# Opening loads of layer 0: transposed activations, first-norm gains and the first weight block regrouped into four combined DMAs, with the opening ScalarE, VectorE and TensorE order rearranged to match

A Trainium2 kernel in raw Bass, reviewed for correctness before it was run.

## The reference

~~~python
import jax, jax.numpy as jnp
from jax import lax
import numpy as np
D_MODEL = 1024
BATCH = 1
SEQ = 256
DEPTH = 2
HEAD_DIM = 64
MOBA_HEADS = 8
SWA_HEADS = 8
SWA_KV_HEADS = 2
MOBA_WIDTH = MOBA_HEADS * HEAD_DIM
SWA_WIDTH = SWA_HEADS * HEAD_DIM
SWA_KV_WIDTH = SWA_KV_HEADS * HEAD_DIM
MIX_WIDTH = MOBA_WIDTH + SWA_WIDTH
IN_WIDTH = 3 * MOBA_WIDTH + SWA_WIDTH + 2 * SWA_KV_WIDTH
MOBA_BLOCK = 256
MOBA_TOPK = 3
MOBA_Q_CHUNK = 32
SWA_WINDOW = 128
D_FF = -(-8 * D_MODEL // (3 * 256)) * 256
ROPE_THETA = 10000.0
EPS = 1e-6
NEG_INF = -1e30
SPLIT_OFFSETS = [MOBA_WIDTH, 2 * MOBA_WIDTH, 3 * MOBA_WIDTH,
                 3 * MOBA_WIDTH + SWA_WIDTH, 3 * MOBA_WIDTH + SWA_WIDTH + SWA_KV_WIDTH]
kernel_name = "hymba_moba_swa_sink_sandwich_trunk"
def rms_norm(x, g):
    xf = x.astype(jnp.float32)
    y = xf * lax.rsqrt(jnp.mean(xf * xf, axis=-1, keepdims=True) + EPS)
    return (y * g.astype(jnp.float32)).astype(x.dtype)
def rope_tables(seq):
    inv = 1.0 / (ROPE_THETA ** (jnp.arange(0, HEAD_DIM, 2, dtype=jnp.float32) / HEAD_DIM))
    ang = jnp.arange(seq, dtype=jnp.float32)[:, None] * inv[None, :]
    return jnp.cos(ang), jnp.sin(ang)
def apply_rope(x, cos, sin):
    x1, x2 = jnp.split(x.astype(jnp.float32), 2, axis=-1)
    c = cos[None, :, None, :]
    s = sin[None, :, None, :]
    return jnp.concatenate([x1 * c - x2 * s, x2 * c + x1 * s], axis=-1).astype(x.dtype)
def moba_attention(q, k, v):
    b, s, h, d = q.shape
    nb = -(-s // MOBA_BLOCK)
    pad = nb * MOBA_BLOCK - s
    scale = d ** -0.5
    qh = jnp.transpose(q, (0, 2, 1, 3))
    def to_blocks(a):
        a = jnp.pad(jnp.transpose(a, (0, 2, 1, 3)), ((0, 0), (0, 0), (0, pad), (0, 0)))
        return a.reshape(b, h, nb, MOBA_BLOCK, d)
    kb, vb = to_blocks(k), to_blocks(v)
    k_mean = jnp.mean(kb.astype(jnp.float32), axis=3)
    q_blk = jnp.arange(s) // MOBA_BLOCK
    gate = jnp.einsum('bhtd,bhnd->bhtn', qh.astype(jnp.float32), k_mean)
    fully_past = jnp.arange(nb)[None, :] < q_blk[:, None]
    gate = jnp.where(fully_past, gate, -jnp.inf)
    n_sel = min(MOBA_TOPK, nb)
    _, sel = lax.top_k(gate, n_sel)
    nc = s // MOBA_Q_CHUNK
    def to_chunks(a):
        a = a.reshape(a.shape[:2] + (nc, MOBA_Q_CHUNK) + a.shape[3:])
        return jnp.moveaxis(a, 2, 0)
    bi = jnp.arange(b)[:, None, None, None]
    hi = jnp.arange(h)[None, :, None, None]
    def chunk_fn(args):
        qc, selc, ci = args
        t = ci * MOBA_Q_CHUNK + jnp.arange(MOBA_Q_CHUNK)
        blk = t[0] // MOBA_BLOCK
        ks = kb[bi, hi, selc]
        vs = vb[bi, hi, selc]
        valid = jnp.arange(n_sel) < blk
        lp = jnp.einsum('bhcd,bhcjkd->bhcjk', qc, ks,
                        preferred_element_type=jnp.float32) * scale
        lp = jnp.where(valid[None, None, None, :, None], lp, NEG_INF)
        lp = lp.reshape(b, h, MOBA_Q_CHUNK, n_sel * MOBA_BLOCK)
        k_own = lax.dynamic_index_in_dim(kb, blk, axis=2, keepdims=False)
        v_own = lax.dynamic_index_in_dim(vb, blk, axis=2, keepdims=False)
        lo = jnp.einsum('bhcd,bhkd->bhck', qc, k_own,
                        preferred_element_type=jnp.float32) * scale
        kpos = blk * MOBA_BLOCK + jnp.arange(MOBA_BLOCK)
        lo = jnp.where(kpos[None, :] <= t[:, None], lo, NEG_INF)
        p = jax.nn.softmax(jnp.concatenate([lp, lo], axis=-1), axis=-1)
        pp = p[..., :n_sel * MOBA_BLOCK].reshape(b, h, MOBA_Q_CHUNK, n_sel, MOBA_BLOCK)
        po = p[..., n_sel * MOBA_BLOCK:]
        return (jnp.einsum('bhcjk,bhcjkd->bhcd', pp.astype(v.dtype), vs)
                + jnp.einsum('bhck,bhkd->bhcd', po.astype(v.dtype), v_own))
    o = lax.map(chunk_fn, (to_chunks(qh), to_chunks(sel), jnp.arange(nc)))
    o = jnp.moveaxis(o, 0, 2).reshape(b, h, s, d)
    return jnp.transpose(o, (0, 2, 1, 3))
def swa_sink_attention(q, k, v, sinks):
    b, s, hq, d = q.shape
    hkv = k.shape[2]
    g = hq // hkv
    w = SWA_WINDOW
    nblk = s // w
    scale = d ** -0.5
    qb = q.reshape(b, nblk, w, hkv, g, d)
    def band(a):
        ab = a.reshape(b, nblk, w, hkv, d)
        prev = jnp.pad(ab, ((0, 0), (1, 0), (0, 0), (0, 0), (0, 0)))[:, :-1]
        return jnp.concatenate([prev, ab], axis=2)
    kb, vb = band(k), band(v)
    logits = jnp.einsum('bnqhgd,bnphd->bhgnqp', qb, kb,
                        preferred_element_type=jnp.float32) * scale
    qpos = jnp.arange(nblk)[:, None, None] * w + jnp.arange(w)[None, :, None]
    kpos = jnp.arange(nblk)[:, None, None] * w - w + jnp.arange(2 * w)[None, None, :]
    diff = qpos - kpos
    mask = (diff >= 0) & (diff < w) & (kpos >= 0)
    logits = jnp.where(mask, logits, NEG_INF)
    sink = jnp.broadcast_to(sinks.astype(jnp.float32).reshape(hkv, g)[None, :, :, None, None, None],
                            logits.shape[:-1] + (1,))
    p = jax.nn.softmax(jnp.concatenate([logits, sink], axis=-1), axis=-1)[..., :-1]
    o = jnp.einsum('bhgnqp,bnphd->bnqhgd', p.astype(v.dtype), vb)
    return o.reshape(b, s, hq, d)
def hybrid_layer(x, cos, sin, w_in, b_in, w_out, g_attn_pre, g_attn_post, g_moba_out,
                 g_swa_out, sinks, g_ffn_pre, g_ffn_post, w_gate, w_up, w_down):
    b, s, _ = x.shape
    h = rms_norm(x, g_attn_pre)
    proj = jnp.einsum('bsd,de->bse', h, w_in) + b_in
    mq, mk, mv, sq, sk, sv = jnp.split(proj, SPLIT_OFFSETS, axis=-1)
    mq = apply_rope(mq.reshape(b, s, MOBA_HEADS, HEAD_DIM), cos, sin)
    mk = apply_rope(mk.reshape(b, s, MOBA_HEADS, HEAD_DIM), cos, sin)
    mv = mv.reshape(b, s, MOBA_HEADS, HEAD_DIM)
    sq = apply_rope(sq.reshape(b, s, SWA_HEADS, HEAD_DIM), cos, sin)
    sk = apply_rope(sk.reshape(b, s, SWA_KV_HEADS, HEAD_DIM), cos, sin)
    sv = sv.reshape(b, s, SWA_KV_HEADS, HEAD_DIM)
    mo = rms_norm(moba_attention(mq, mk, mv).reshape(b, s, MOBA_WIDTH), g_moba_out)
    so = rms_norm(swa_sink_attention(sq, sk, sv, sinks).reshape(b, s, SWA_WIDTH), g_swa_out)
    mix = jnp.concatenate([mo, so], axis=-1)
    x = x + rms_norm(jnp.einsum('bse,ed->bsd', mix, w_out), g_attn_post)
    h = rms_norm(x, g_ffn_pre)
    f = jax.nn.silu(jnp.einsum('bsd,df->bsf', h, w_gate)) * jnp.einsum('bsd,df->bsf', h, w_up)
    x = x + rms_norm(jnp.einsum('bsf,fd->bsd', f, w_down), g_ffn_post)
    return x
def setup_inputs(seed: int = 0) -> dict:
    key = jax.random.key(seed)
    ks = jax.random.split(key, 16)
    f32 = jnp.float32
    def nrm(k, shape, scale):
        return jax.random.normal(k, shape, f32) * scale
    def gain(k, width):
        return 1.0 + 0.05 * jax.random.normal(k, (DEPTH, width), f32)
    return {
        "x": jax.random.normal(ks[0], (BATCH, SEQ, D_MODEL), f32),
        "w_in": nrm(ks[1], (DEPTH, D_MODEL, IN_WIDTH), D_MODEL ** -0.5),
        "b_in": nrm(ks[2], (DEPTH, IN_WIDTH), 0.02),
        "w_out": nrm(ks[3], (DEPTH, MIX_WIDTH, D_MODEL), MIX_WIDTH ** -0.5),
        "g_attn_pre": gain(ks[4], D_MODEL),
        "g_attn_post": gain(ks[5], D_MODEL),
        "g_moba_out": gain(ks[6], MOBA_WIDTH),
        "g_swa_out": gain(ks[7], SWA_WIDTH),
        "attn_sinks": nrm(ks[8], (DEPTH, SWA_HEADS), 0.5),
        "g_ffn_pre": gain(ks[9], D_MODEL),
        "g_ffn_post": gain(ks[10], D_MODEL),
        "w_gate": nrm(ks[11], (DEPTH, D_MODEL, D_FF), D_MODEL ** -0.5),
        "w_up": nrm(ks[12], (DEPTH, D_MODEL, D_FF), D_MODEL ** -0.5),
        "w_down": nrm(ks[13], (DEPTH, D_FF, D_MODEL), D_FF ** -0.5),
    }
def reference(x, w_in, b_in, w_out, g_attn_pre, g_attn_post, g_moba_out, g_swa_out,
              attn_sinks, g_ffn_pre, g_ffn_post, w_gate, w_up, w_down):
    cos, sin = rope_tables(x.shape[1])
    for i in range(DEPTH):
        x = hybrid_layer(x, cos, sin, w_in[i], b_in[i], w_out[i], g_attn_pre[i], g_attn_post[i],
                         g_moba_out[i], g_swa_out[i], attn_sinks[i], g_ffn_pre[i], g_ffn_post[i],
                         w_gate[i], w_up[i], w_down[i])
    return x
_drawn_inputs = setup_inputs
def setup_inputs(seed=0):
    import zlib
    import numpy as np
    out = dict(_drawn_inputs(seed))
    spreads = {}
    factors = {'attn_sinks': 3.348}
    for name, (base, spread) in spreads.items():
        noise = np.random.default_rng([zlib.crc32(name.encode()), seed]).standard_normal(out[name].shape)
        drawn = base * np.exp(spread * noise) if base else spread * noise
        out[name] = __import__('jax').numpy.asarray(drawn.astype(out[name].dtype))
    for name, factor in factors.items():
        out[name] = (out[name] * factor).astype(out[name].dtype)
    return out
~~~

## The kernel before

This version passed the check below.

Parts that the change does not touch are left out, as marked.

~~~python
from contextlib import ExitStack
import concourse.bass as bass
from concourse import mybir
F32 = mybir.dt.float32
F32R = mybir.dt.float32r
BF16 = mybir.dt.bfloat16
ACT = mybir.ActivationFunctionType
ALU = mybir.AluOpType
AX = mybir.AxisListType
P = 128
D = 1024
T = 2
SEQ = P * T
HEAD = 64
HEADS = 8
GROUP = HEADS * HEAD
KV = 2 * HEAD
IN = 4 * GROUP + 2 * KV
FF = 2816
BANK = 512
SCALE = HEAD ** -0.5
EPS = 1e-6
NEG = -1e30
MOBA, SWA = 0, 1
BLOCK = 2048
BLOCKS = [("in", 0, 8, 3 * GROUP + GROUP, 256)]
for col in (3 * GROUP, GROUP, 0, 2 * GROUP):
    BLOCKS += [("in", k, 4, col, BANK) for k in (0, 4)]
FIRST_OUT = len(BLOCKS)
BLOCKS += [("out", k, 4, col, BANK) for k in (4, 0) for col in (0, BANK)]
FIRST_FFN = len(BLOCKS)
FFN_CHUNKS = -(-FF // BANK)
for c in range(FF // BANK):
    BLOCKS += [(m, k, 4, c * BANK, BANK) for m in ("gate", "up") for k in (0, 4)]
LAST = FFN_CHUNKS - 1
LAST_COLS = FF - LAST * BANK
BLOCKS += [("both", k, 4, LAST * BANK, BANK) for k in (0, 4)]
FIRST_DOWN = len(BLOCKS)
KF = FF // P
KF_OWN = 20
BLOCKS += [("down", k, 2, 0, D) for k in range(0, KF, 2)]
NB = len(BLOCKS)
PROJ_COLS = [(4 * GROUP, 256), (3 * GROUP, BANK), (GROUP, BANK), (0, BANK), (2 * GROUP, BANK)]
EARLY = {0: ((0, 2), (2, 4), (4, 6), (6, 8)), 1: ((0, 2), (2, 4))}
RAW = 3
SLOTS = 4
SKIP_AT = 38
# ... lines 48 to 66 left out
ROUNDS = [(0, (0, 1, 2, 3)), (1, (0, 1)), (1, (2, 3))]
# ... lines 68 to 80 left out
HOLDS = [[] for _ in range(8)]
# ... lines 82 to 101 left out
        for r in range(3 if g == SWA else 2):
            HOLDS[4 + j] += [("scores", g, r, j), ("pt", g, r, j)]
    HOLDS[4 + j].append(("ht", 1, j, 1))
HOLDS[6] += [("ht", 0, 0, 0), ("qk", 0, 0), ("qk", 1, 0), ("qk", 0, 1), ("qk", 1, 1), ("qk", 2, 0), ("qk", 2, 1),
             ("qk", 3, 0), ("qk", 3, 1), ("mix", SWA, 0), ("mix", SWA, 1), ("mix", MOBA, 0), ("mix", MOBA, 1),
             ("ht", 1, 0, 0)]
HOLDS[7] += [("ht", 0, 1, 0), ("proj", 0, 1), ("pv", SWA, 0), ("pv", SWA, 1), ("pv", MOBA, 0), ("pv", MOBA, 1), ("ht", 1, 1, 0)]
BANK_OF = {name: b for b in range(8) for name in HOLDS[b]}
def trunk(nc, x_in, b_in, g_attn_pre, g_attn_post, g_moba, g_swa, sinks_in,
          g_ffn_pre, g_ffn_post, w_blocks, cos_in, sin_in, xT_first_in, xT_second_in, out):
    depth = b_in.shape[0]
    with ExitStack() as ctx:
        def sb(name, shape, dt=F32):
            return ctx.enter_context(nc.sbuf_tensor(name, shape, dt))
        def sem(name):
            return ctx.enter_context(nc.semaphore(name))
        x = sb("x", [P, T, D])
        actT = {s: sb("actT_" + s, [P, D // P, SEQ], F32R) for s in "hl"}
        fT = {s: sb("fT_" + s, [P, KF_OWN, SEQ], F32R) for s in "hl"}
# ... lines 121 to 127 left out
        stage = work[:, 0, :]
        roped = {(ci, t): work[:, 1 + (T * ci + t - T) % 3, :] for ci in range(1, 4) for t in range(T)}
        probs, probsT = ({(g, r): work[:, (at - 4 if (g, r) == (MOBA, 2) else at):][:, 0:2, :]
                          for g in (SWA, MOBA) for r in range(3)} for at in (4, 6))
        o = [work[:, 8 + t, :] for t in range(T)]
        roped.update({(0, t): o[t][:, 0:KV] for t in range(T)})
        rope_tmp = work[:, 10, :]
        y = [work[:, 0:2, :], work[:, 4:6, :]]
        work_row = work[:].rearrange("p a n -> p (a n)")
        xT_row = [work_row[:, 4 * BANK - D // P:4 * BANK + D], work_row[:, 4 * BANK + D:4 * BANK + 2 * D]]
        xT = [work_row[:, 4 * BANK + t * D:4 * BANK + (t + 1) * D].rearrange("p (k n) -> p k n", n=P) for t in range(T)]
        gT = work_row[:, 4 * BANK - D // P:4 * BANK]
        still = work[:, 9, :].bitcast(BF16)
        silu = [work[:, 6 + t, :] for t in range(T)]
        f = [work[:, 8 + t, :] for t in range(T)]
        squares = [work[:, 2 + t, :] for t in range(T)]
        crossed = [work[:, 4 + t, :] for t in range(T)]
        v = {MOBA: sb("v_moba", [P, T, GROUP]), SWA: sb("v_swa", [P, T, KV])}
        qT = {g: sb(f"qT_{g}", [P, 4, SEQ]) for g in (MOBA, SWA)}
        kT = {MOBA: sb("kT_0", [P, 4, SEQ]), SWA: sb("kT_1", [P, 1, SEQ])}
        ident = sb("ident", [P, P])
# ... lines 149 to 156 left out
        norms = sb("norms", [P, 16])
        ss_x, rstd_x = norms[:, 0:2], norms[:, 2:4]
        ss_y, rstd_y = norms[:, 4:8].rearrange("p (t c) -> p t c", t=T), norms[:, 8:10]
        ss_o, rstd_o = norms[:, 10:12], norms[:, 12:14]
        constants = sb("constants", [P, 2])
        minus_half, eps = constants[:, 0:1], constants[:, 1:2]
        junk = [[silu[t].bitcast(BF16) for t in range(T)], [rope_tmp.bitcast(BF16)] * T]
        bank = [ctx.enter_context(nc.psum_tensor(f"bank{b}", [P, BANK], F32)) for b in range(8)]
        x_in_done = [sem(f"x_in_done{t}") for t in range(T)]
        xT_in_done = [sem(f"xT_in_done{t}") for t in range(T)]
        still_ready = sem("still_ready")
        part_in = {(b, p): sem(f"part_in{b}_{p}") for b in EARLY for p in range(len(EARLY[b]) - 1)}
        hiT_first = [sem(f"hiT_first{t}") for t in range(T)]
        loT_first = [sem(f"loT_first{t}") for t in range(T)]
        hi_part = {bp: sem("hi_part%d_%d" % bp) for bp in part_in}
        lo_part = {bp: sem("lo_part%d_%d" % bp) for bp in part_in}
        tables_in = sem("tables_in")
        bias_in = [sem(f"bias_in{n}") for n in range(2)]
        gain_ffn_in = sem("gain_ffn_in")
        sinks_loaded = sem("sinks_loaded")
        gain_a_in = sem("gain_a_in")
        gain_b_in = sem("gain_b_in")
        raw_in = [sem(f"raw_in{r}") for r in range(RAW)]
        places_free = sem("places_free")
        out_done = sem("out_done")
# ... lines 182 to 214 left out
        HELD = [Order(names) for names in HOLDS]
        RAW_IN = [Order([b for b in range(NB) if slot(b, RAW) == n]) for n in range(RAW)]
        USED = Order([b for b in range(NB) if not completes(b, T - 1)])
        tiles = [(ph, t) for ph in range(2) for t in range(T)]
        X_READY, ROWS, SQ_X, R_X, R_Y = (Order(tiles) for _ in range(5))
        SQ_Y = Order([(ph, t, c) for ph, t in tiles for c in range(2)])
        groups = [(SWA, 0), (SWA, 1), (MOBA, 0), (MOBA, 1)]
        O_READY, R_O, O_SCALED = (Order(groups) for _ in range(3))
        later = [(1, 1), (2, 0), (2, 1), (3, 0), (3, 1)]
        turns = [(0, 0), (1, 0), (0, 1)] + later
        def turned(L, key):
            return len(turns) * L + turns.index(key) + 1
        rounds = [(g, r) for g in (SWA, MOBA) for r in range(3)]
        MAX = Order([(g, r, j) for g, r in rounds for j in range(2)])
        PV = Order([(g, r, j) for g, r in rounds for j in range(2) if r == 1 or j == 0])
        SINK_ARG, SINK_EXP = Order([0, 1]), Order([0, 1])
        HIT = Order([("ht", 0, 0, 0), ("ht", 0, 0, 1), ("ht", 0, 1, 0), ("ht", 0, 1, 1), ("mix", SWA, 0),
                     ("mix", SWA, 1), ("mix", MOBA, 0), ("mix", MOBA, 1), ("ht", 1, 0, 0), ("ht", 1, 0, 1),
                     ("ht", 1, 1, 0), ("ht", 1, 1, 1)])
        F_PARTS = Order([(c, t) for c in range(FFN_CHUNKS) for t in range(T)])
# ... lines 235 to 251 left out
        def early_cols(b, p):
            n = BLOCKS[b][4]
            return slice(EARLY[b][p][0] * n, EARLY[b][p][1] * n)
        def tokens(t):
            return slice(t * P, (t + 1) * P)
        def broadcast(row, width):
# ... lines 258 to 260 left out
        def _(sp):
            def place_free(sem, count):
                sp.wait_ge(sem, count)
                sp.sem_inc(places_free, 1)
            def load_block(L, b, wait=True):
                r = slot(b, RAW)
                if wait:
                    place_free(lo_ready, L * NB + before(b, RAW) + 1)
                sp.dma_start(raw[:, r, :], w_blocks[L, b]).then_inc(raw_in[r], 16)
            def load_bias(L, ci):
                col, n = PROJ_COLS[ci]
                sp.dma_start(bias[:, ci % 2, 0:n], broadcast(b_in[L, col:col + n], n)).then_inc(bias_in[ci % 2], 16)
            def load_sinks(L):
                sp.dma_start(sinks[:].rearrange("p j i -> p (j i)"), broadcast(sinks_in[L], HEADS)
                             ).then_inc(sinks_loaded, 16)
            def projected(L, ci, t):
                name = ("proj", ci, t)
                place_free(drained[BANK_OF[name]], HELD[BANK_OF[name]].done(L, name) + 1)
            def load_part(b, p):
                cols = early_cols(b, p)
                sp.dma_start(raw[:, b, cols], w_blocks[0, b, :, cols]).then_inc(part_in.get((b, p), raw_in[b]), 16)
            sp.dma_start(xT_row[0], xT_first_in).then_inc(xT_in_done[0], 16)
            for p in range(4):
                load_part(0, p)
            sp.dma_start(xT_row[1], xT_second_in).then_inc(xT_in_done[1], 16)
            load_part(1, 0)
            load_part(1, 1)
            load_block(0, 2, wait=False)
            load_bias(0, 0)
            sp.dma_start(cos[:], cos_in.rearrange("(t p) n -> p t n", p=P)).then_inc(tables_in, 16)
            sp.dma_start(sin[:], sin_in.rearrange("(t p) n -> p t n", p=P)).then_inc(tables_in, 16)
            sp.dma_start(x[:, 0, :], x_in[0, 0:P, :]).then_inc(x_in_done[0], 16)
            load_block(0, 3)
            sp.dma_start(x[:, 1, :], x_in[0, P:SEQ, :]).then_inc(x_in_done[1], 16)
            load_sinks(0)
            load_bias(0, 1)
            for L in range(depth):
                for b in range(RAW + 1, NB):
                    load_block(L, b)
                    if b == 6:
                        place_free(rows_ready, ROWS.done(L, (0, 1)))
                        sp.dma_start(gain_a[:, 0:GROUP], broadcast(g_moba[L], GROUP)).then_inc(gain_a_in, 16)
                        sp.dma_start(gain_a[:, GROUP:D], broadcast(g_swa[L], GROUP)).then_inc(gain_a_in, 16)
                        sp.dma_start(gain_b[:], broadcast(g_attn_post[L], D)).then_inc(gain_b_in, 16)
                    if b == 7:
                        projected(L, 0, 1)
# ... lines 307 to 313 left out
                    if b == 15:
                        projected(L, 4, 1)
                        sp.dma_start(gain_ffn, broadcast(g_ffn_pre[L], D)).then_inc(gain_ffn_in, 16)
                    if b == 24:
                        place_free(x_ready, X_READY.done(L, (0, 1)))
                        sp.dma_start(gain_b[:], broadcast(g_ffn_post[L], D)).then_inc(gain_b_in, 16)
                if L < depth - 1:
                    following = L + 1
                    place_free(rows_ready, ROWS.done(L, (1, 1)))
                    sp.dma_start(gain_a[:], broadcast(g_attn_pre[following], D)).then_inc(gain_a_in, 16)
                    load_bias(following, 0)
                    load_bias(following, 1)
                    load_sinks(following)
                    for b in range(RAW + 1):
                        load_block(following, b)
            sp.wait_ge(x_ready, X_READY.done(depth - 1, (1, 0)))
            sp.dma_start(out[0, tokens(0), :], x[:, 0, :]).then_inc(out_done, 16)
            for c in range(2):
                sp.wait_ge(half_ready, c + 1)
                cols = slice(c * BANK, (c + 1) * BANK)
                sp.dma_start(out[0, tokens(1), cols], x[:, 1, cols]).then_inc(out_done, 16)
            sp.wait_ge(out_done, 16 * 3)
        @block.gpsimd
        def _(pool):
            for b in range(8):
                pool.sem_inc(drained[b], 1)
            pool.sem_inc(block_used, USED.n)
            for t in range(T):
                for half in range(2):
                    b = BANK_OF["ht", 0, t, half]
                    HELD[b].tick(("ht", 0, t, half))
                    pool.sem_inc(full[b], 1)
                    pool.sem_inc(drained[b], 1)
                    HIT.tick(("ht", 0, t, half))
                    pool.sem_inc(hiT_ready, 1)
                ROWS.tick((0, t))
                pool.sem_inc(rows_ready, 1)
# ... lines 351 to 353 left out
            nc.gpsimd.memset(eps, EPS).then_inc(const_ready, 1)
            pool.wait_ge(const_ready, 4)
            nc.gpsimd.affine_select(out=ident[:], in_=ident[:], compare_op=ALU.not_equal, fill=1.0, base=0,
                                    pattern=[[-1, P]], channel_multiplier=1).then_inc(const_ready, 1)
# ... lines 358 to 362 left out
            PER_LAYER = 12
            n_step = [0]
            def link(L, ins):
                n_step[0] += 1
                ins.then_inc(pool_step, 1)
                pool.wait_ge(pool_step, n_step[0])
            def rms_x(L, ph, t):
                pool.wait_ge(squares_x, SQ_X.done(L, (ph, t)))
                nc.gpsimd.tensor_tensor(ss_x[:, t:t + 1], ss_x[:, t:t + 1], eps, ALU.add).then_inc(eps_added, 1)
                pool.wait_ge(eps_added, R_X.done(L, (ph, t)))
                nc.gpsimd.tensor_tensor(rstd_x[:, t:t + 1], ss_x[:, t:t + 1], minus_half, ALU.pow
                                        ).then_inc(rstd_x_ready, 1)
                R_X.tick((ph, t))
            def rms_y(L, ph, t):
                pool.wait_ge(squares_y, SQ_Y.done(L, (ph, t, 0)))
                add = nc.gpsimd.tensor_tensor(ss_y[:, t, 0:1], ss_y[:, t, 0:1], eps, ALU.add)
                if (L, ph, t) == (depth - 1, 1, 1):
# ... lines 380 to 382 left out
                if (L, ph, t) == (depth - 1, 1, 1):
                    pool.wait_ge(last_sum_ready, 1)
                else:
                    pool.wait_ge(squares_y, SQ_Y.done(L, (ph, t, 1)))
                    link(L, nc.gpsimd.tensor_tensor(ss_y[:, t, 0:1], ss_y[:, t, 0:1], ss_y[:, t, 1:2], ALU.add))
                nc.gpsimd.tensor_tensor(rstd_y[:, t:t + 1], ss_y[:, t, 0:1], minus_half, ALU.pow
                                        ).then_inc(rstd_y_ready, 1)
                R_Y.tick((ph, t))
            def rms_o(L, g, t):
                b = BANK_OF["pv", g, t]
                pool.wait_ge(drained[b], HELD[b].done(L, ("pv", g, t)) + 1)
                link(L, nc.gpsimd.tensor_tensor(ss_o[:, t:t + 1], ss_o[:, t:t + 1], eps, ALU.add))
                nc.gpsimd.tensor_tensor(rstd_o[:, t:t + 1], ss_o[:, t:t + 1], minus_half, ALU.pow
                                        ).then_inc(rstd_o_ready, 1)
                R_O.tick((g, t))
            def exchange(L, c, t):
                pool.wait_ge(squares_ready[t], f_count(L, c))
                if L or c:
                    pool.wait_ge(f_lo_ready, F_PARTS.before(L, (c, t)) - 1)
                n = 32 * f_blocks(c)
                for i in range(4):
                    for j in range(4):
                        ins = nc.gpsimd.tensor_copy(crossed[t][32 * j:32 * j + 32, i * n:(i + 1) * n],
                                                    squares[t][32 * i:32 * i + 32, j * n:(j + 1) * n])
                ins.then_inc(crossed_in[t], 1)
            pool.wait_ge(const_ready, 8)
            rms_x(0, 0, 0)
            rms_x(0, 0, 1)
# ... lines 411 to 430 left out
        def _(act):
            def hi(L, b, wait=True):
                r = slot(b, RAW)
                act.wait_ge(raw_in[r], RAW_IN[r].done(L, b) * 16)
                last = before(b)
                if last < 0 and completes(last % NB, T - 1):
                    pass
                elif completes(last % NB, T - 1):
                    name = completes(last, T - 1)[-1]
                    act.wait_ge(full[BANK_OF[name]], HELD[BANK_OF[name]].done(L, name))
                elif wait:
                    act.wait_ge(block_used, USED.done(L, last % NB) + (USED.n if last >= 0 else 0))
                nc.scalar.activation(w["h"][:, slot(b), :], raw[:, r, :], ACT.Copy).then_inc(hi_ready, 1)
            def hi_early(b, p):
                cols = early_cols(b, p)
                act.wait_ge(part_in.get((b, p), raw_in[b]), 16)
                nc.scalar.activation(w["h"][:, b, cols], raw[:, b, cols], ACT.Copy
                                     ).then_inc(hi_part.get((b, p), hi_ready), 1)
            def hiT_early(t, k0, k1):
                if k0 == 0:
                    act.wait_ge(xT_in_done[t], 16)
                for k in range(k0, k1):
                    nc.scalar.activation(actT["h"][:, k, tokens(t)], xT[t][:, k, :], ACT.Copy, scale=gT[:, k:k + 1]
                                         ).then_inc(hiT_first[t], 1)
            def after(L, b):
                for c in freed_by(b):
                    hi(L, c)
            def hiT(L, name):
                b = BANK_OF[name]
                dst, k, nk, t = transposed(name)
                act.wait_ge(full[b], HELD[b].done(L, name))
                nc.scalar.activation(dst["h"][:, k:k + nk, tokens(t)],
                                     bank[b][:, 0:nk * P].rearrange("p (k n) -> p k n", k=nk), ACT.Copy
                                     ).then_inc(hiT_ready, 1)
                HIT.tick(name)
            def hi_f(L, c, t):
                act.wait_ge(crossed_in[t], f_count(L, c))
                nc.scalar.activation(f_part("h", c, t), f_view(c, t), ACT.Copy).then_inc(f_hi_ready, 1)
                F_PARTS.tick((c, t))
            def sum_x(L, ph, t):
                into = junk[ph][t] if (L, ph) != (0, 0) else work[:, 9 * t, :].bitcast(BF16)
                nc.scalar.activation(into, x[:, t, :], ACT.Square, scale=D ** -0.5,
                                     accum_out=ss_x[:, t:t + 1]).then_inc(squares_x, 1)
                SQ_X.tick((ph, t))
            def sum_y(L, ph, t, halves=(0, 1)):
                for c in halves:
                    name = ("down" if ph else "out", t, c)
                    b = BANK_OF[name]
                    act.wait_ge(full[b], HELD[b].done(L, name))
                    nc.scalar.activation(y[t][:, c, :], bank[b][:], ACT.Square, scale=D ** -0.5,
                                         accum_out=ss_y[:, t, c:c + 1]).then_inc(squares_y, 1)
                    SQ_Y.tick((ph, t, c))
            def keep_qk(L, ci, t):
                b = BANK_OF["qk", ci, t]
                act.wait_ge(full[b], HELD[b].done(L, ("qk", ci, t)))
                dst = (kT[SWA], qT[SWA], kT[MOBA], qT[MOBA])[ci]
                n = dst.shape[1]
                nc.scalar.activation(dst[:, :, tokens(t)], bank[b][:, 0:n * P].rearrange("p (i n) -> p i n", i=n),
                                     ACT.Copy).then_inc(drained[b], 1)
            def exps(L, g, r):
                t, pairs = ROUNDS[r]
                keys = P * (t + 1)
                for j in range(2):
                    b = BANK_OF["scores", g, r, j]
                    act.wait_ge(max_ready, MAX.done(L, (g, r, j)))
                    if (g, r) not in ((SWA, 0), (MOBA, 2)):
                        pg, pr = rounds[rounds.index((g, r)) - 1]
                        act.wait_ge(full[4 + j], HELD[4 + j].done(L, ("pt", pg, pr, j)))
                    for n, i in enumerate(pairs):
                        last = nc.scalar.activation(probs[g, r][:, j, n * keys:(n + 1) * keys],
                                                    bank[b][:, n * keys:(n + 1) * keys], ACT.Exp,
                                                    bias=neg_max[:, g, t, j, i:i + 1], scale=-1.0,
                                                    accum_out=row_sum[:, g, t, j, i:i + 1])
                    last.then_inc(drained[b], 1)
            def keep_probsT(L, g, r):
                for j in range(2):
                    b = BANK_OF["pt", g, r, j]
                    act.wait_ge(full[b], HELD[b].done(L, ("pt", g, r, j)))
                    if (g, r) not in ((SWA, 0), (MOBA, 2)):
                        pg, pr = rounds[rounds.index((g, r)) - 1]
                        if j == 0 or pr == 1:
                            act.wait_ge(probsT_used, PV.done(L, (pg, pr, j)))
                        else:
                            act.wait_ge(full[7], HELD[7].done(L, ("pv", pg, ROUNDS[pr][0])))
                    nc.scalar.activation(probsT[g, r][:, j, :], bank[b][:], ACT.Copy).then_inc(drained[b], 1)
            def sink_exps(L, t):
                act.wait_ge(sink_arg_ready, SINK_ARG.done(L, t))
                nc.scalar.activation(sink_exp[:], sink_exp[:], ACT.Exp).then_inc(sink_exp_ready, 1)
                SINK_EXP.tick(t)
            def sum_o(L, g, t):
                b = BANK_OF["pv", g, t]
                act.wait_ge(o_ready, O_READY.done(L, (g, t)))
                nc.scalar.activation(bank[b][:], o[t], ACT.Square, scale=GROUP ** -0.5, accum_out=ss_o[:, t:t + 1]
                                     ).then_inc(drained[b], 1)
            def silus(L, c, t):
                n = min(BANK, FF - c * BANK)
                name = ("gate" if c < LAST else "both", c, t)
                b = BANK_OF[name]
                act.wait_ge(full[b], HELD[b].done(L, name))
                if c == 0:
                    act.wait_ge(rstd_x_ready, R_X.done(L, (1, t)))
                else:
                    bu = BANK_OF["up", c - 1, t]
                    act.wait_ge(drained[bu], HELD[bu].done(L, ("up", c - 1, t)) + 1)
                nc.scalar.activation(silu[t][:, 0:n], bank[b][:, 0:n], ACT.Silu, scale=rstd_x[:, t:t + 1]
                                     ).then_inc(drained[b] if c < LAST else last_silu_ready, 1)
            hiT_early(0, 0, 4)
            hi_early(0, 0)
            hi_early(0, 1)
            hiT_early(0, 4, 6)
            hi_early(0, 2)
            hiT_early(0, 6, 8)
            hi_early(0, 3)
            hiT_early(1, 0, 8)
            hi_early(1, 0)
            hi_early(1, 1)
            hi(0, 2, wait=False)
            act.wait_ge(x_in_done[0], 16)
            sum_x(0, 0, 0)
            hi(0, 3)
            act.wait_ge(x_in_done[1], 16)
            act.wait_ge(full[BANK_OF["proj", 0, 0]], HELD[BANK_OF["proj", 0, 0]].done(0, ("proj", 0, 0)))
            sum_x(0, 0, 1)
            for L in range(depth):
# ... lines 555 to 606 left out
                after(L, 9)
                act.wait_ge(x_ready, X_READY.done(L, (0, 0)))
                sum_x(L, 1, 0)
                after(L, 10)
# ... lines 611 to 615 left out
                after(L, 12)
                act.wait_ge(x_ready, X_READY.done(L, (0, 1)))
                sum_x(L, 1, 1)
                hiT(L, ("ht", 1, 1, 0))
# ... lines 620 to 645 left out
                if L < depth - 1:
                    hi(L + 1, 0)
                    act.wait_ge(x_ready, X_READY.done(L, (1, 0)))
                    sum_x(L + 1, 0, 0)
                    hiT(L + 1, ("ht", 0, 0, 0))
# ... lines 651 to 654 left out
                if L < depth - 1:
                    hi(L + 1, 3)
                    act.wait_ge(x_ready, X_READY.done(L, (1, 1)))
                    sum_x(L + 1, 0, 1)
        @block.vector
        def _(dve):
            PER_LAYER = 14
            n_step = [0]
            def link(L, ins):
                n_step[0] += 1
                ins.then_inc(dve_step, 1)
                dve.wait_ge(dve_step, n_step[0])
            def lo(L, b):
# ... lines 668 to 670 left out
            def after(L, b):
                for c in freed_by(b):
                    lo(L, c)
            def lo_early(b, p):
                cols = early_cols(b, p)
                if (b, p) in hi_part:
                    dve.wait_ge(hi_part[b, p], 1)
                else:
                    dve.wait_ge(hi_ready, b + 1)
                nc.vector.tensor_tensor(w["l"][:, b, cols], raw[:, b, cols], w["h"][:, b, cols].bitcast(F32),
                                        ALU.subtract).then_inc(lo_part.get((b, p), lo_ready), 1)
            def loT_early(t, k0, k1):
                for k in range(k0, k1):
                    dve.wait_ge(hiT_first[t], k + 1)
                    nc.vector.scalar_tensor_tensor(actT["l"][:, k, tokens(t)], xT[t][:, k, :], gT[:, k:k + 1],
                                                   actT["h"][:, k, tokens(t)].bitcast(F32), ALU.mult, ALU.subtract
                                                   ).then_inc(loT_first[t], 1)
            def loT(L, name):
                b = BANK_OF[name]
                dst, k, nk, t = transposed(name)
                dve.wait_ge(hiT_ready, HIT.done(L, name))
                nc.vector.tensor_tensor(dst["l"][:, k:k + nk, tokens(t)],
                                        bank[b][:, 0:nk * P].rearrange("p (k n) -> p k n", k=nk),
                                        dst["h"][:, k:k + nk, tokens(t)].bitcast(F32), ALU.subtract
# ... lines 695 to 704 left out
            def project(L, ci, t):
# ... lines 706 to 709 left out
                if ci == 0:
                    dve.wait_ge(rstd_x_ready, R_X.done(L, (0, t)))
                dve.wait_ge(full[b], HELD[b].done(L, ("proj", ci, t)))
                dst = v[MOBA][:, t, :] if ci == 4 else stage
                if ci < 4 and (L, ci, t) != (0, 0, 0):
                    dve.wait_ge(rotated, turned(L, (ci, t)) - 1)
                if ci == 0:
                    n = KV
# ... lines 718 to 723 left out
            def rotate(L, ci, t, n):
# ... lines 725 to 729 left out
                if (ci, t) in ((2, 1), (3, 0), (3, 1)):
                    past = {(2, 1): (1, 0), (3, 0): (1, 1), (3, 1): (2, 0)}[ci, t]
                    held = BANK_OF[("qk", *past)]
                    dve.wait_ge(full[held], HELD[held].done(L, ("qk", *past)))
                dve.wait_ge(drained[b], HELD[b].done(L, ("proj", ci, t)) + 1)
                whole = [P, heads, 2, half]
                c = cos[:, t, :].unsqueeze(1).unsqueeze(1).broadcast_to(whole)
# ... lines 737 to 747 left out
            def maxima(L, g, r):
# ... lines 749 to 755 left out
                if g == SWA and r == 0:
                    dve.wait_ge(sinks_loaded, (L + 1) * 16)
                    nc.vector.tensor_scalar(neg_sinks[:], sinks[:], -1.0, None, ALU.mult).then_inc(neg_sinks_ready, 1)
                    dve.wait_ge(neg_sinks_ready, L + 1)
                for j in range(2):
                    b = BANK_OF["scores", g, r, j]
                    dve.wait_ge(full[b], HELD[b].done(L, ("scores", g, r, j)))
                    for q, head in enumerate(pairs):
                        own = bank[b][:, q * keys:(q + 1) * keys]
                        ins = nc.vector.tensor_tensor_reduce(
                            own, own, mask, -SCALE, neg_sinks[:, j, head:head + 1] if g == SWA else -NEG,
                            ALU.add, ALU.min, neg_max[:, g, t, j, head:head + 1])
                    ins.then_inc(max_ready, 1)
                    MAX.tick((g, r, j))
                if g == SWA and r != 1:
# ... lines 771 to 774 left out
            def normalise(L, g, t):
                b = BANK_OF["pv", g, t]
                sums = row_sum[:, g, t, :, :].rearrange("p j i -> p (j i)")
                dve.wait_ge(full[b], HELD[b].done(L, ("pv", g, t)))
                if g == SWA:
                    dve.wait_ge(sink_exp_ready, SINK_EXP.done(L, t))
# ... lines 781 to 823 left out
            def swiglu(L, c, t):
                n = min(BANK, FF - c * BANK)
                name = ("up" if c < LAST else "both", c, t)
                b = BANK_OF[name]
                dve.wait_ge(full[b], HELD[b].done(L, name))
                if c < LAST:
                    bg = BANK_OF["gate", c, t]
# ... lines 831 to 844 left out
                    dve.wait_ge(crossed_in[t], f_count(L, c) - 1)
                nc.vector.transpose(squares[t][:, 0:n].rearrange("p (j k b) -> p j k b", j=4, b=32),
                                    f[t][:, 0:n].rearrange("p (k j b) -> p j k b", j=4, b=32)
                                    ).then_inc(squares_ready[t], 1)
            def lo_f(L, c, t):
                dve.wait_ge(f_hi_ready, F_PARTS.done(L, (c, t)))
                nc.vector.tensor_tensor(f_part("l", c, t), f_view(c, t), f_part("h", c, t).bitcast(F32), ALU.subtract
                                        ).then_inc(f_lo_ready, 1)
            nc.vector.memset(still, 0.0).then_inc(still_ready, 1)
            dve.wait_ge(xT_in_done[0], 16)
            loT_early(0, 0, 4)
            lo_early(0, 0)
            lo_early(0, 1)
            loT_early(0, 4, 6)
            lo_early(0, 2)
            loT_early(0, 6, 8)
            lo_early(0, 3)
            dve.wait_ge(xT_in_done[1], 16)
            loT_early(1, 0, 8)
            lo_early(1, 0)
            lo_early(1, 1)
            lo(0, 2)
            for L in range(depth):
                if L == 0:
                    project(L, 0, 0)
                    lo(L, 3)
                    project(L, 1, 0)
                    project(L, 0, 1)
# ... lines 873 to 993 left out
        def _(pe):
# ... lines 995 to 1040 left out
            def early(b, t, p, *products, last=False):
# ... lines 1042 to 1044 left out
                for s, r in products:
                    if (b, p) in hi_part:
                        pe.wait_ge((lo_part if r == "l" else hi_part)[b, p], 1)
                    else:
                        pe.wait_ge(lo_ready if r == "l" else hi_ready, b + 1)
# ... lines 1050 to 1062 left out
            def transpose(L, name, src, n):
                out_ = claim(L, name)
                for q in range(n):
                    ins = nc.tensor.transpose(out_[:, q * P:(q + 1) * P], src(q), ident[:])
                ins.then_inc(full[BANK_OF[name]], 1)
            def rows(L, ph, t):
                pe.wait_ge(rows_ready, ROWS.done(L, (ph, t)))
                for half in range(2):
                    transpose(L, ("ht", ph, t, half), lambda q: y[t][:, half, q * P:(q + 1) * P], 4)
            def qk(L, ci, t):
                pe.wait_ge(rotated, turned(L, (ci, t)))
                transpose(L, ("qk", ci, t), lambda q: roped[ci, t][:, q * P:(q + 1) * P], 1 if ci == 0 else 4)
            def scores(L, g, r):
# ... lines 1076 to 1082 left out
                for n, i in enumerate(pairs):
                    for j in range(2):
# ... lines 1085 to 1089 left out
                        if last:
                            ins.then_inc(full[b], 1)
            def probs_transposed(L, g, r, j):
                landed(L, ("scores", g, r, j))
                transpose(L, ("pt", g, r, j), lambda q: probs[g, r][:, j, q * P:(q + 1) * P], 4)
            def values(L, g, r, j):
# ... lines 1096 to 1115 left out
                if j == 1 and r != 1:
                    ins.then_inc(full[b], 1)
                else:
                    ins.then_inc(probsT_used, 1)
                    PV.tick((g, r, j))
            def mix(L, g, t):
                pe.wait_ge(o_scaled, O_SCALED.done(L, (g, t)))
                transpose(L, ("mix", g, t), lambda q: o[t][:, q * P:(q + 1) * P], 4)
            def f_landed(L, c):
                pe.wait_ge(f_lo_ready, F_PARTS.done(L, (c, T - 1)))
            def rows_landed(L, ph, t):
                for half in range(2):
                    landed(L, ("ht", ph, t, half))
            hh, hl, lh = ("h", "h"), ("h", "l"), ("l", "h")
            warm(15)
            for t in range(T):
                early(0, t, 0, hh, lh, hl)
                early(0, t, 1, hh, lh, hl)
                early(0, t, 2, hh, lh, hl)
                early(0, t, 3, hh, lh, hl, last=True).then_inc(full[BANK_OF["proj", 0, t]], 1)
            early(1, 0, 0, hh, lh)
            early(1, 1, 0, hh, lh)
            early(1, 0, 0, hl)
            early(1, 1, 0, hl)
            early(1, 0, 1, hh, lh)
            early(1, 1, 1, hh, lh)
            early(1, 0, 1, hl)
            early(1, 1, 1, hl).then_inc(block_used, 1)
            USED.tick(1)
            pe.wait_ge(const_ready, 8)
# ... lines 1146 to 1276 left out
def kernel(**inputs):
# ... lines 1278 to 1287 left out
    arrays["w_blocks"] = np.empty((depth, NB, P, BLOCK), np.float32)
    for b, (m, k, nk, col, n) in enumerate(BLOCKS):
        tile = weights[m][:, k * P:(k + nk) * P, col:col + n].reshape(depth, nk, P, n)
        arrays["w_blocks"][:, b] = tile.transpose(0, 2, 1, 3).reshape(depth, P, BLOCK)
    steps = np.arange(0, HEAD, 2, dtype=np.float32) / np.float32(HEAD)
    inverse = np.float32(1.0) / np.float32(10000.0) ** steps
    angle = np.arange(SEQ, dtype=np.float32)[:, None] * inverse[None, :]
    arrays["rope_cos"] = np.cos(angle)
    arrays["rope_sin"] = np.sin(angle)
    turned = arrays["x"].reshape(T, P, D // P, P).transpose(0, 3, 2, 1).reshape(T, P, D)
    gains = arrays["g_attn_pre"][0].reshape(D // P, P).T
    arrays["x_first_transposed"] = np.ascontiguousarray(np.concatenate([gains, turned[0]], axis=1))
    arrays["x_second_transposed"] = np.ascontiguousarray(turned[1])
    args = [nc.dram_tensor("in_" + n, a.shape, mybir.dt.from_np(a.dtype), kind="ExternalInput").ap()
            for n, a in arrays.items()]
    args.append(nc.dram_tensor("out", (1, SEQ, D), F32, kind="ExternalOutput").ap())
    trunk(nc, *args)
    got = run(nc, [{"in_" + n: a for n, a in arrays.items()}], core_ids=[0])
    return got.results[0]["out"]
~~~

## The change

The kernel should start real matmuls sooner. Each of four DMAs now brings everything one K-pair needs: both token tiles of the transposed input and the matching 512 columns of weight block 0, with the gains in front of the first. ScalarE, VectorE and TensorE then work group by group, alternating the two token tiles. Block 0 no longer passes through raw slot 0, so block 3 can be fetched without waiting and the slot's semaphore count is topped up by GpSimd.

~~~diff
--- before.py
+++ after.py
@@ -107,9 +107,9 @@
              ("ht", 1, 0, 0)]
 HOLDS[7] += [("ht", 0, 1, 0), ("proj", 0, 1), ("pv", SWA, 0), ("pv", SWA, 1), ("pv", MOBA, 0), ("pv", MOBA, 1), ("ht", 1, 1, 0)]
 BANK_OF = {name: b for b in range(8) for name in HOLDS[b]}
 def trunk(nc, x_in, b_in, g_attn_pre, g_attn_post, g_moba, g_swa, sinks_in,
-          g_ffn_pre, g_ffn_post, w_blocks, cos_in, sin_in, xT_first_in, xT_second_in, out):
+          g_ffn_pre, g_ffn_post, w_blocks, cos_in, sin_in, first_lead_in, first_rest_in, out):
     depth = b_in.shape[0]
     with ExitStack() as ctx:
         def sb(name, shape, dt=F32):
             return ctx.enter_context(nc.sbuf_tensor(name, shape, dt))
@@ -133,11 +133,14 @@
         roped.update({(0, t): o[t][:, 0:KV] for t in range(T)})
         rope_tmp = work[:, 10, :]
         y = [work[:, 0:2, :], work[:, 4:6, :]]
         work_row = work[:].rearrange("p a n -> p (a n)")
-        xT_row = [work_row[:, 4 * BANK - D // P:4 * BANK + D], work_row[:, 4 * BANK + D:4 * BANK + 2 * D]]
-        xT = [work_row[:, 4 * BANK + t * D:4 * BANK + (t + 1) * D].rearrange("p (k n) -> p k n", n=P) for t in range(T)]
-        gT = work_row[:, 4 * BANK - D // P:4 * BANK]
+        LEAD = D // P
+        gT = work_row[:, 0:LEAD]
+        first_group = [work_row[:, LEAD + 1024 * p:LEAD + 1024 * (p + 1)] for p in range(4)]
+        first_raw = [m[:, 2 * P:6 * P] for m in first_group]
+        xT = [[first_group[k // 2][:, (6 * t + k % 2) * P:(6 * t + k % 2 + 1) * P] for k in range(D // P)]
+              for t in range(T)]
         still = work[:, 9, :].bitcast(BF16)
         silu = [work[:, 6 + t, :] for t in range(T)]
         f = [work[:, 8 + t, :] for t in range(T)]
         squares = [work[:, 2 + t, :] for t in range(T)]
@@ -162,15 +165,16 @@
         minus_half, eps = constants[:, 0:1], constants[:, 1:2]
         junk = [[silu[t].bitcast(BF16) for t in range(T)], [rope_tmp.bitcast(BF16)] * T]
         bank = [ctx.enter_context(nc.psum_tensor(f"bank{b}", [P, BANK], F32)) for b in range(8)]
         x_in_done = [sem(f"x_in_done{t}") for t in range(T)]
-        xT_in_done = [sem(f"xT_in_done{t}") for t in range(T)]
+        group_in = [sem(f"group_in{p}") for p in range(4)]
         still_ready = sem("still_ready")
-        part_in = {(b, p): sem(f"part_in{b}_{p}") for b in EARLY for p in range(len(EARLY[b]) - 1)}
+        part_in = {(1, 0): sem("part_in1_0")}
         hiT_first = [sem(f"hiT_first{t}") for t in range(T)]
         loT_first = [sem(f"loT_first{t}") for t in range(T)]
-        hi_part = {bp: sem("hi_part%d_%d" % bp) for bp in part_in}
-        lo_part = {bp: sem("lo_part%d_%d" % bp) for bp in part_in}
+        parts = [(b, p) for b in EARLY for p in range(len(EARLY[b]) - 1)]
+        hi_part = {bp: sem("hi_part%d_%d" % bp) for bp in parts}
+        lo_part = {bp: sem("lo_part%d_%d" % bp) for bp in parts}
         tables_in = sem("tables_in")
         bias_in = [sem(f"bias_in{n}") for n in range(2)]
         gain_ffn_in = sem("gain_ffn_in")
         sinks_loaded = sem("sinks_loaded")
@@ -278,20 +282,19 @@
                 place_free(drained[BANK_OF[name]], HELD[BANK_OF[name]].done(L, name) + 1)
             def load_part(b, p):
                 cols = early_cols(b, p)
                 sp.dma_start(raw[:, b, cols], w_blocks[0, b, :, cols]).then_inc(part_in.get((b, p), raw_in[b]), 16)
-            sp.dma_start(xT_row[0], xT_first_in).then_inc(xT_in_done[0], 16)
-            for p in range(4):
-                load_part(0, p)
-            sp.dma_start(xT_row[1], xT_second_in).then_inc(xT_in_done[1], 16)
+            sp.dma_start(work_row[:, 0:LEAD + 1024], first_lead_in).then_inc(group_in[0], 16)
+            for p in range(1, 4):
+                sp.dma_start(first_group[p], first_rest_in[p - 1]).then_inc(group_in[p], 16)
             load_part(1, 0)
             load_part(1, 1)
             load_block(0, 2, wait=False)
             load_bias(0, 0)
             sp.dma_start(cos[:], cos_in.rearrange("(t p) n -> p t n", p=P)).then_inc(tables_in, 16)
             sp.dma_start(sin[:], sin_in.rearrange("(t p) n -> p t n", p=P)).then_inc(tables_in, 16)
             sp.dma_start(x[:, 0, :], x_in[0, 0:P, :]).then_inc(x_in_done[0], 16)
-            load_block(0, 3)
+            load_block(0, 3, wait=False)
             sp.dma_start(x[:, 1, :], x_in[0, P:SEQ, :]).then_inc(x_in_done[1], 16)
             load_sinks(0)
             load_bias(0, 1)
             for L in range(depth):
@@ -337,8 +340,9 @@
         def _(pool):
             for b in range(8):
                 pool.sem_inc(drained[b], 1)
             pool.sem_inc(block_used, USED.n)
+            pool.sem_inc(raw_in[0], 16)
             for t in range(T):
                 for half in range(2):
                     b = BANK_OF["ht", 0, t, half]
                     HELD[b].tick(("ht", 0, t, half))
@@ -442,16 +446,15 @@
                     act.wait_ge(block_used, USED.done(L, last % NB) + (USED.n if last >= 0 else 0))
                 nc.scalar.activation(w["h"][:, slot(b), :], raw[:, r, :], ACT.Copy).then_inc(hi_ready, 1)
             def hi_early(b, p):
                 cols = early_cols(b, p)
-                act.wait_ge(part_in.get((b, p), raw_in[b]), 16)
-                nc.scalar.activation(w["h"][:, b, cols], raw[:, b, cols], ACT.Copy
+                act.wait_ge(group_in[p] if b == 0 else part_in.get((b, p), raw_in[b]), 16)
+                nc.scalar.activation(w["h"][:, b, cols], raw[:, b, cols] if b else first_raw[p], ACT.Copy
                                      ).then_inc(hi_part.get((b, p), hi_ready), 1)
             def hiT_early(t, k0, k1):
-                if k0 == 0:
-                    act.wait_ge(xT_in_done[t], 16)
                 for k in range(k0, k1):
-                    nc.scalar.activation(actT["h"][:, k, tokens(t)], xT[t][:, k, :], ACT.Copy, scale=gT[:, k:k + 1]
+                    act.wait_ge(group_in[k // 2], 16)
+                    nc.scalar.activation(actT["h"][:, k, tokens(t)], xT[t][k], ACT.Copy, scale=gT[:, k:k + 1]
                                          ).then_inc(hiT_first[t], 1)
             def after(L, b):
                 for c in freed_by(b):
                     hi(L, c)
@@ -467,9 +470,9 @@
                 act.wait_ge(crossed_in[t], f_count(L, c))
                 nc.scalar.activation(f_part("h", c, t), f_view(c, t), ACT.Copy).then_inc(f_hi_ready, 1)
                 F_PARTS.tick((c, t))
             def sum_x(L, ph, t):
-                into = junk[ph][t] if (L, ph) != (0, 0) else work[:, 9 * t, :].bitcast(BF16)
+                into = junk[ph][t] if (L, ph) != (0, 0) else work[:, 10 - t, :].bitcast(BF16)
                 nc.scalar.activation(into, x[:, t, :], ACT.Square, scale=D ** -0.5,
                                      accum_out=ss_x[:, t:t + 1]).then_inc(squares_x, 1)
                 SQ_X.tick((ph, t))
             def sum_y(L, ph, t, halves=(0, 1)):
@@ -533,16 +536,13 @@
                     bu = BANK_OF["up", c - 1, t]
                     act.wait_ge(drained[bu], HELD[bu].done(L, ("up", c - 1, t)) + 1)
                 nc.scalar.activation(silu[t][:, 0:n], bank[b][:, 0:n], ACT.Silu, scale=rstd_x[:, t:t + 1]
                                      ).then_inc(drained[b] if c < LAST else last_silu_ready, 1)
-            hiT_early(0, 0, 4)
-            hi_early(0, 0)
-            hi_early(0, 1)
-            hiT_early(0, 4, 6)
-            hi_early(0, 2)
-            hiT_early(0, 6, 8)
-            hi_early(0, 3)
-            hiT_early(1, 0, 8)
+            for p in range(4):
+                hiT_early(0, 2 * p, 2 * p + 1)
+                hi_early(0, p)
+                hiT_early(0, 2 * p + 1, 2 * p + 2)
+                hiT_early(1, 2 * p, 2 * p + 2)
             hi_early(1, 0)
             hi_early(1, 1)
             hi(0, 2, wait=False)
             act.wait_ge(x_in_done[0], 16)
@@ -676,14 +676,14 @@
                 if (b, p) in hi_part:
                     dve.wait_ge(hi_part[b, p], 1)
                 else:
                     dve.wait_ge(hi_ready, b + 1)
-                nc.vector.tensor_tensor(w["l"][:, b, cols], raw[:, b, cols], w["h"][:, b, cols].bitcast(F32),
+                nc.vector.tensor_tensor(w["l"][:, b, cols], raw[:, b, cols] if b else first_raw[p], w["h"][:, b, cols].bitcast(F32),
                                         ALU.subtract).then_inc(lo_part.get((b, p), lo_ready), 1)
             def loT_early(t, k0, k1):
                 for k in range(k0, k1):
                     dve.wait_ge(hiT_first[t], k + 1)
-                    nc.vector.scalar_tensor_tensor(actT["l"][:, k, tokens(t)], xT[t][:, k, :], gT[:, k:k + 1],
+                    nc.vector.scalar_tensor_tensor(actT["l"][:, k, tokens(t)], xT[t][k], gT[:, k:k + 1],
                                                    actT["h"][:, k, tokens(t)].bitcast(F32), ALU.mult, ALU.subtract
                                                    ).then_inc(loT_first[t], 1)
             def loT(L, name):
                 b = BANK_OF[name]
@@ -850,18 +850,14 @@
                 dve.wait_ge(f_hi_ready, F_PARTS.done(L, (c, t)))
                 nc.vector.tensor_tensor(f_part("l", c, t), f_view(c, t), f_part("h", c, t).bitcast(F32), ALU.subtract
                                         ).then_inc(f_lo_ready, 1)
             nc.vector.memset(still, 0.0).then_inc(still_ready, 1)
-            dve.wait_ge(xT_in_done[0], 16)
-            loT_early(0, 0, 4)
-            lo_early(0, 0)
-            lo_early(0, 1)
-            loT_early(0, 4, 6)
-            lo_early(0, 2)
-            loT_early(0, 6, 8)
-            lo_early(0, 3)
-            dve.wait_ge(xT_in_done[1], 16)
-            loT_early(1, 0, 8)
+            for p in range(4):
+                dve.wait_ge(group_in[p], 16)
+                loT_early(0, 2 * p, 2 * p + 1)
+                lo_early(0, p)
+                loT_early(0, 2 * p + 1, 2 * p + 2)
+                loT_early(1, 2 * p, 2 * p + 2)
             lo_early(1, 0)
             lo_early(1, 1)
             lo(0, 2)
             for L in range(depth):
@@ -1127,13 +1123,13 @@
                 for half in range(2):
                     landed(L, ("ht", ph, t, half))
             hh, hl, lh = ("h", "h"), ("h", "l"), ("l", "h")
             warm(15)
-            for t in range(T):
-                early(0, t, 0, hh, lh, hl)
-                early(0, t, 1, hh, lh, hl)
-                early(0, t, 2, hh, lh, hl)
-                early(0, t, 3, hh, lh, hl, last=True).then_inc(full[BANK_OF["proj", 0, t]], 1)
+            for p in range(4):
+                for t in range(T):
+                    ins = early(0, t, p, hh, lh, hl, last=p == 3)
+                    if p == 3:
+                        ins.then_inc(full[BANK_OF["proj", 0, t]], 1)
             early(1, 0, 0, hh, lh)
             early(1, 1, 0, hh, lh)
             early(1, 0, 0, hl)
             early(1, 1, 0, hl)
@@ -1293,12 +1289,14 @@
     inverse = np.float32(1.0) / np.float32(10000.0) ** steps
     angle = np.arange(SEQ, dtype=np.float32)[:, None] * inverse[None, :]
     arrays["rope_cos"] = np.cos(angle)
     arrays["rope_sin"] = np.sin(angle)
-    turned = arrays["x"].reshape(T, P, D // P, P).transpose(0, 3, 2, 1).reshape(T, P, D)
+    turned = arrays["x"].reshape(T, P, D // P, P).transpose(0, 3, 2, 1).reshape(T, P, 4, 2 * P)
     gains = arrays["g_attn_pre"][0].reshape(D // P, P).T
-    arrays["x_first_transposed"] = np.ascontiguousarray(np.concatenate([gains, turned[0]], axis=1))
-    arrays["x_second_transposed"] = np.ascontiguousarray(turned[1])
+    opening = arrays["w_blocks"][0, 0].reshape(P, 4, 4 * P)
+    groups = [np.concatenate([turned[0][:, p], opening[:, p], turned[1][:, p]], axis=1) for p in range(4)]
+    arrays["first_lead"] = np.ascontiguousarray(np.concatenate([gains, groups[0]], axis=1))
+    arrays["first_rest"] = np.ascontiguousarray(np.stack(groups[1:]))
     args = [nc.dram_tensor("in_" + n, a.shape, mybir.dt.from_np(a.dtype), kind="ExternalInput").ap()
             for n, a in arrays.items()]
     args.append(nc.dram_tensor("out", (1, SEQ, D), F32, kind="ExternalOutput").ap())
     trunk(nc, *args)
~~~

## The check

The check is the build for the chip, then a run in the instruction-level simulator with its race detector on. The run must end, and the outputs must be finite and agree with the reference within bounds. The ways it can end:

A. it passes
B. a data race: two accesses to the same memory (SBUF, PSUM or DRAM) that nothing orders, a PSUM bank conflict among them
C. a semaphore race: a wait that different increments can meet, or an increment or clear that is not ordered with a wait and can change what the wait sees
D. deadlock or hang: instructions wait on each other for ever, whether the build finds the cycle, the simulator stops, or the run times out
E. NaN or inf turns up in an output or on the way
F. wrong values: finite, but they differ from the reference by more than the check allows
G. a read of memory that was never written or still holds another tile's data, or an access out of bounds
H. the build refuses the kernel: no space, an operand or instruction that the hardware rules do not allow, or a check of the builder such as low-precision accumulation
I. the chip stops the program with an error

## The review, before the run

**Layout.** `turned` becomes (t, partition, p, 256), so `groups[p]` is 256 columns of tile 0, 512 of weights and 256 of tile 1.
- `xT[t][k]` starts at `(6 * t + k % 2) * P`: 0 or 128 for t=0, 768 or 896 for t=1.
- `first_raw[p]` is columns 256..767. `opening[:, p]` is block columns 512p..512p+511, which equals `early_cols(0, p)`.
- `first_lead` is 8+1024 wide, matching `work_row[:, 0:LEAD + 1024]`. Dict order matches the new `trunk` parameters.

**Extent in `work`.** The four groups end at column 4104, so they cover rows 0..7 and the first 8 columns of row 8. `still` in row 9 is untouched. The overlaps to settle are `stage` (row 0), `roped` (rows 1..3 and the start of row 8), and later `probs` and `probsT`.

**ScalarE reads against VectorE writes.** Before `project(0, 0, 0)`, VectorE has waited for `hiT_first[t]` up to 8 on both tiles, `hi_part[0, 0..2]` and `hi_ready` ≥ 1. Every ScalarE read of the groups and of `gT` is therefore finished. Later ScalarE writes to `probs` follow VectorE's `max_ready`.

**VectorE reads against VectorE writes.** This is the least trusted place. `gT` now lies in columns 0..7 of row 0, and `stage` is row 0.
- `full` for ("proj", 0, 0) fires after tile 0's p=3. TensorE then needs only `loT_first[1]` ≥ 6.
- So `loT_early(1, 6, 8)`, which reads `gT[:, 6:8]`, is ordered before the write to `stage` only by VectorE program order, with three large subtractions between them.
- This is a write after a read on one in-order engine, not the stale read-after-write hazard of the Trainium skill's VectorE page. A very strict detector could still object, and `project` does guard later `stage` writes with `rotated`.
- `roped[(0, 0)]` overlaps the tail of `xT[1][7]`, but `rotate` first waits for `drained`, which a later VectorE instruction raises.

**Scratch of `sum_x`.** Tile 0 now writes row 10 (`rope_tmp`). Its first VectorE use follows `squares_x` → `rstd_x_ready` → `project`. Tile 1 still writes row 9, after `full` of proj(0, 0), so the warm-up reads are done. `project(0, 1)` waits for the second `rstd_x_ready` before row 9 is reused.

**`raw_in[0]`.** `RAW_IN[0]` still counts block 0, so `hi(0, 3)` waits for 32: 16 from `pool.sem_inc(raw_in[0], 16)` and 16 from block 3's DMA.
- The two are unordered, but both are needed to reach 32.
- Block 6's DMA waits for `lo_ready` ≥ 4, which lies behind that wait, so no third source can fill the count early.
- No wait for 16 on this semaphore is visible any more. Mixing DMA and engine increments is unusual; the skill's DMA page advises a dedicated semaphore that is zero at first use.

**`load_block(0, 3, wait=False)`.** Nothing fills or reads raw slot 0 before block 3, so the old wait has no purpose. `places_free` gets one increment fewer; every visible use is an increment.

**Part semaphores.** `parts` is (0,0), (0,1), (0,2), (1,0), the old key set. `hi_early(0, 3)` and `lo_early(0, 3)` still raise `hi_ready` and `lo_ready`. `part_in` keeps only (1,0), and `load_part(1, 1)` still uses `raw_in[1]`.

**Engine order and deadlock.** `hiT_first[t]` rises in k order and `loT_early` waits k+1 on the matching tile. ScalarE and VectorE use the same order within each group. Neither needs TensorE before `sum_x(0, 0, 1)`, and by then everything TensorE needs has been issued.

**PSUM.** ("proj", 0, 1) is in bank 7. Its visible list opens with ("ht", 0, 1, 0) and does not hold ("proj", 0, 0), so the two interleaved accumulations use different banks. Block 1 already interleaved tiles in this way. Per tile the accumulation order is unchanged, so the numerics are too. Reuse of `w` slot 0 waits for `full` of ("proj", 0, 1), still the last use of block 0.

**Uninitialised reads.** Each group is written whole before its `group_in` wait passes, and `gT` arrives with group 0.

Chances: A 68%, B 16%, C 6%, D 2%, E 1%, F 3%, G 2%, H 1%, I 1%.

Forecast: A

## The result

The version failed with a data race.

~~~text
RaceCondition: Single-core race (core 0)
WRITE(work) without proper synchronization with prior op READ(work) which is DVE instruction #20, but this WRITE is only synchronized with DVE instructions through #19.
Prior Instruction I-1765 : DVE TensorScalarPtr wait:S[hiT_first1]>=7 out=[dt.float32r@actT_l_set+1664:[[2048, 128], [1, 128]]] in=[dt.float32@work_set+3848:[[5632, 128], [1, 128]], dt.float32@work_set+6:[[5632, 128], [1, 1]], dt.float32@actT_h_set+1664:[[2048, 128], [1, 128]]] op0=AluOpType.mult reverse0=False op1=AluOpType.subtract reverse1=False apply_transpose=False is_tensor_scalar_addr=False is_scalar_tensor_tensor=True is_tensor_tensor_scan=False negate_second_output=False  update:S[loT_first1]++1
Current Instruction I-1778 : DVE TensorScalarPtr out=[dt.float32@work_set:[[5632, 128], [1, 128]]] in=[dt.float32@bank2_set:[[512, 128], [1, 128]], dt.float32@norms_set+2:[[16, 128], [1, 1]], dt.float32@bias_set:[[1024, 128], [1, 128]]] op0=AluOpType.mult reverse0=False op1=AluOpType.add reverse1=False apply_transpose=False is_tensor_scalar_addr=False is_scalar_tensor_tensor=True is_tensor_tensor_scan=False negate_second_output=False  update:S[drained2]++1
~~~

## The repair

A later version passed the same check. Against the failing version:

~~~diff
--- before.py
+++ after.py
@@ -705,18 +705,20 @@
             def project(L, ci, t):
                 b = BANK_OF["proj", ci, t]
                 n = PROJ_COLS[ci][1]
                 if t == 0:
                     dve.wait_ge(bias_in[ci % 2], (L * (3 - ci % 2) + ci // 2 + 1) * 16)
                 if ci == 0:
                     dve.wait_ge(rstd_x_ready, R_X.done(L, (0, t)))
                 dve.wait_ge(full[b], HELD[b].done(L, ("proj", ci, t)))
                 dst = v[MOBA][:, t, :] if ci == 4 else stage
+                if (L, ci, t) == (0, 0, 0):
+                    dve.wait_ge(loT_first[1], D // P)
                 if ci < 4 and (L, ci, t) != (0, 0, 0):
                     dve.wait_ge(rotated, turned(L, (ci, t)) - 1)
                 if ci == 0:
                     n = KV
                     nc.vector.scalar_tensor_tensor(v[SWA][:, t, :], bank[b][:, KV:2 * KV], rstd_x[:, t:t + 1],
                                                    bias[:, 0, KV:2 * KV], ALU.mult, ALU.add)
                 nc.vector.scalar_tensor_tensor(dst[:, 0:n], bank[b][:, 0:n], rstd_x[:, t:t + 1],
                                                bias[:, ci % 2, 0:n], ALU.mult, ALU.add).then_inc(drained[b], 1)
                 if ci < 4:
~~~

## Why

**The two accesses.** The change moved the gains to the front of the scratch tensor: `gT = work_row[:, 0:LEAD]`, columns 0..7 of row 0. Row 0 is also `stage = work[:, 0, :]`, which `project` writes. For `ci == 0` the width is `KV` = 128, so `project(0, 0, 0)` writes columns 0..127 of `work`. That is the current instruction in the message, which writes `work_set` from offset 0 and reads `bank2_set`.

The prior instruction is one trip of `loT_early`. It waits for `hiT_first1` ≥ 7, so k = 6 on tile 1. Its tensor input is at 8 + 3·1024 + 6·128 = 3848, as printed. That range does not meet the write. Its scalar operand `work_set+6` is `gT[:, 6:7]`, and it does.

**Why "#20" and "through #19".** The opening VectorE stream is the memset of `still` (#1), then five instructions per group. Group 3 gives:
- #17: `loT_early(0, 6, 7)`
- #18: `lo_early(0, 3)`
- #19: `loT_early(0, 7, 8)`
- #20 and #21: `loT_early(1, 6, 8)`

Before the write, `project` waits on `full[b]`, which TensorE raises after `early(0, 0, 3, ...)`. TensorE then has tile 1 through group 2 (#16), the group 3 weights (#18) and tile 0 complete (#19). It does not need tile 1 of group 3 until the next call. The waits on `bias_in` (a DMA) and on `rstd_x_ready` (ScalarE, then GpSimd) add no later VectorE instruction. The write is thus ordered after #19 only, while #20 still counts as reading column 6. By the same reasoning #21, which reads column 7, is exposed too; the tool printed one pair.

**Why the earlier version passed.** There `gT` sat in the last 8 columns of row 3 and the `xT` rows began at row 4. The VectorE opening reads did not touch row 0. Row 0 was then used by `sum_x` for tile 0, and `rstd_x_ready` ordered that. The exemption `(L, ci, t) != (0, 0, 0)` on the `rotated` wait fitted this: the first trip had no earlier VectorE access to `stage` to wait for. The change gave it several and left the exemption.

**The repair.** Its only addition is `dve.wait_ge(loT_first[1], D // P)` for `(L, ci, t) == (0, 0, 0)`, placed before both writes of `project`. Each of the eight `loT_early` instructions for tile 1 adds one to `loT_first[1]`. A count of 8 therefore means that all of them, #20 and #21 included, have finished. This is a real ordering, not a way around the checker. It cannot deadlock: the eight instructions stand earlier in the VectorE stream and need only ScalarE and the group DMAs.

The wait also covers #21's read of `xT[1][7]` (columns 3976..4103), whose last eight columns overlap `roped[(0, 0)]` at 4096. Whether that second overlap would have been reported without the repair is not settled; `rotate` also waits for `drained[b]`, raised by a later VectorE instruction.

The repaired version passed with the remaining changed parts untouched, among them the `raw_in[0]` top-up, `wait=False` on block 3, the group layout and the new TensorE order. None of these was a fault under this check. The runs do not show what the extra wait costs in time.

## On a chip

Probably only the checker objects, but no run on a chip is shown. The Trainium skill's PSUM page calls that engine's queue strict FIFO, and its VectorE page reports that one intervening VectorE instruction cured a stale read-after-write; here `lo_early(1, 0)`, `lo_early(1, 1)`, `lo(0, 2)` and the `v[SWA]` write lie between the read and the write. Nothing shown measures a write after a read, so harm is not strictly excluded.

## The review in hindsight

The review found the exact pair, called it the least trusted place, and then forecast A with B at 16%. It stated that `loT_early(1, 6, 8)` is ordered before the `stage` write "only by VectorE program order", and correctly that TensorE needs only `loT_first[1]` ≥ 6 by then.

What went wrong is the weight put on "This is a write after a read on one in-order engine, not the stale read-after-write hazard". That sentence is true of the code, but it does not say what the race detector accepts. The review allowed that "A very strict detector could still object" and, without evidence, judged that unlikely.

The code argued otherwise. The review itself noted that `project` guards later `stage` writes with `rotated`, apparently a wait on VectorE's own progress (its increments are not printed). The VectorE block also has `link`, which waits on its own increment, and a wait on `neg_sinks_ready` straight after the instruction that raises it. Given that habit, an overlap held only by program order on the one trip that writes `stage` without the `rotated` guard should have moved the forecast to B. The three subtractions in between are distance, not a semaphore.

## What to carry to other kernels

When scratch memory is laid out anew, list every later writer of each range and ask which semaphore value proves that the last reader has finished, readers on the same engine included. Here the race detector did not accept program order within VectorE, even for a write after a read with other instructions between. Look hard at first-trip exemptions such as `!= (0, 0, 0)`: they hold only while every earlier use of the buffer is ordered in some other way. Include small operands, such as a gain column read as a per-partition scalar, in the overlap arithmetic.
